# A change to a kernel

A Trainium2 kernel in raw Bass. Each change is traced through the code before it is run; then its result is given, and at the end why.

## The inputs

From the reference program:

~~~python
D_MODEL = 1024
BATCH = 1
SEQ = 512
DEPTH = 1
PLE_DIM = 256
D_FF = 2816
POOL_WIDTH = 512
POOL_WINDOWS = (2, 4, 8, 16)
POOL_GROUPS = len(POOL_WINDOWS)
POOL_GROUP_DIM = POOL_WIDTH // POOL_GROUPS
HEAD_DIM = 64
N_Q_HEADS = 8
N_KV_HEADS = 2
Q_PER_KV = N_Q_HEADS // N_KV_HEADS
ATTN_WIDTH = N_Q_HEADS * HEAD_DIM
KV_WIDTH = N_KV_HEADS * HEAD_DIM
WINDOW = 128
BLOCK = 128
MIX_IN = POOL_WIDTH + ATTN_WIDTH + 2 * KV_WIDTH
MIX_OUT = POOL_WIDTH + ATTN_WIDTH
EPS = 1e-6
NEG_INF = -1e30
kernel_name = "hymba_pool_swa_sink_macaron_ple"
_drawn_inputs = setup_inputs
def setup_inputs(seed: int = 0) -> dict:
    key = jax.random.key(seed)
    ks = jax.random.split(key, 24)
    f32 = jnp.float32
    def w(k, shape, fan_in):
        return jax.random.normal(k, shape, f32) * (fan_in ** -0.5)
    def gain(k, shape):
        return 1.0 + 0.05 * jax.random.normal(k, shape, f32)
    L = DEPTH
    return {
        "x": jax.random.normal(ks[0], (BATCH, SEQ, D_MODEL), f32),
        "p": jax.random.normal(ks[1], (DEPTH, BATCH, SEQ, PLE_DIM), f32),
        "ffn1_norm": gain(ks[2], (L, D_MODEL)),
        "ffn1_w_gate": w(ks[3], (L, D_MODEL, D_FF), D_MODEL),
        "ffn1_w_up": w(ks[4], (L, D_MODEL, D_FF), D_MODEL),
        "ffn1_w_down": w(ks[5], (L, D_FF, D_MODEL), D_FF),
        "mix_norm": gain(ks[6], (L, D_MODEL)),
        "w_in": w(ks[7], (L, D_MODEL, MIX_IN), D_MODEL),
        "pool_w": w(ks[8], (L, POOL_GROUPS, POOL_GROUP_DIM, POOL_GROUP_DIM), POOL_GROUP_DIM),
        "pool_scale": gain(ks[9], (L, POOL_WIDTH)),
        "q_norm": gain(ks[10], (L, HEAD_DIM)),
        "k_norm": gain(ks[11], (L, HEAD_DIM)),
        "attn_sinks": jax.random.normal(ks[12], (L, N_Q_HEADS), f32),
        "pool_out_norm": gain(ks[13], (L, POOL_WIDTH)),
        "attn_out_norm": gain(ks[14], (L, ATTN_WIDTH)),
        "w_out": w(ks[15], (L, MIX_OUT, D_MODEL), MIX_OUT),
        "ffn2_norm": gain(ks[16], (L, D_MODEL)),
        "ffn2_w_gate": w(ks[17], (L, D_MODEL, D_FF), D_MODEL),
        "ffn2_w_up": w(ks[18], (L, D_MODEL, D_FF), D_MODEL),
        "ffn2_w_down": w(ks[19], (L, D_FF, D_MODEL), D_FF),
        "ple_norm": gain(ks[20], (L, D_MODEL)),
        "w_ple_gate": w(ks[21], (L, D_MODEL, D_MODEL), D_MODEL),
        "w_ple_proj": w(ks[22], (L, PLE_DIM, D_MODEL), PLE_DIM),
    }
def setup_inputs(seed=0):
    import zlib
    import numpy as np
    out = dict(_drawn_inputs(seed))
    spreads = {}
    factors = {'attn_sinks': 6.033, 'ffn2_norm': 4.132, 'ple_norm': 8.0}
    for name, (base, spread) in spreads.items():
        noise = np.random.default_rng([zlib.crc32(name.encode()), seed]).standard_normal(out[name].shape)
        drawn = base * np.exp(spread * noise) if base else spread * noise
        out[name] = __import__('jax').numpy.asarray(drawn.astype(out[name].dtype))
    for name, factor in factors.items():
        out[name] = (out[name] * factor).astype(out[name].dtype)
    return out
~~~

## The kernel

This version passes the check below. Parts that the changes do not touch are left out, as marked.

~~~python
from contextlib import ExitStack
import concourse.bass as bass
from concourse import mybir
F32 = mybir.dt.float32
F32R = mybir.dt.float32r
ALU = mybir.AluOpType
ACT = mybir.ActivationFunctionType
P = 128
EPS = 1e-6
NEG = -1e30
POOL_WINDOWS = (2, 4, 8, 16)
SLOTS = 4
CHUNK = 1024
def layer(nc, x, p, ffn1_norm, ffn1_w_gate, ffn1_w_up, ffn1_w_down, mix_norm, w_in, pool_w, pool_scale,
          q_norm, k_norm, attn_sinks, pool_out_norm, attn_out_norm, w_out, ffn2_norm, ffn2_w_gate,
          ffn2_w_up, ffn2_w_down, ple_norm, w_ple_gate, w_ple_proj, out):
    _, S, D = x.shape
    FF = ffn1_w_gate.shape[2]
    HD = q_norm.shape[1]
    NQ = attn_sinks.shape[1]
    KD = D // P
    NB = S // P
    NF = FF // P
    G = len(POOL_WINDOWS)
    QP = NQ // 2
    PAD = max(POOL_WINDOWS)
    HALF = KD // 2
    GAINS = 4 * KD + 2 * G + QP + 2
    GU = 2 * NF
    DH = NF // 2
    FFN = GU + 2 * DH
    FFN1 = 0
    MIX = FFN1 + FFN
    C_K, C_Q, C_V, C_Q3 = MIX, MIX + 1, MIX + 4, MIX + 5
    C_U = MIX + 6
    C_POOLW = C_U + G
    C_WP = C_POOLW + 1
    C_WA = C_WP + HALF
    FFN2 = C_WA + HALF
    PROJ = FFN2 + FFN
    PLE = PROJ + 2
    CHUNKS = PLE + KD
    TWO_PART = {C_Q, C_Q + 1, C_Q + 2, C_Q3} | {C_WA + i for i in range(HALF)}
    QUADS = NF // 2
    def loads_of(slot, c0, quad=0):
        extra = sum(1 for c in TWO_PART if c <= c0 and c % SLOTS == slot)
        return 16 * (c0 // SLOTS + 1 + extra) + 16 * quad
    es = ExitStack()
    with es:
        def sb(name, shape, dt=F32, stack=es):
            return stack.enter_context(nc.sbuf_tensor(name, shape, dt))
        def sem(name):
            return es.enter_context(nc.semaphore(name))
# ... lines 54 to 59 left out
        rstd = sb("rstd", [P, S])
        sumsq = sb("sumsq", [P, S])
# ... lines 62 to 104 left out
        bank = [es.enter_context(nc.psum_tensor(f"bank{i}", [P, S], F32)) for i in range(8)]
# ... lines 106 to 108 left out
        w_hi_done, w_ready, w_used = sem("w_hi_done"), sem("w_ready"), sem("w_used")
# ... lines 110 to 127 left out
        pool_done, pool_hi_done, pool_sq_done, pool_ready, pool_summed = (
            sem("pool_done"), sem("pool_hi_done"), sem("pool_sq_done"), sem("pool_ready"), sem("pool_summed"))
        pool_stat, pool_ln, pool_rstd = sem("pool_stat"), sem("pool_ln"), sem("pool_rstd")
# ... lines 131 to 143 left out
        def f32(ap):
            return ap.bitcast(F32)
        def halves(n):
            return ([4, 5, 6, 7], [0, 1, 2, 3]) if n == 0 else ([0, 1, 2, 3], [4, 5, 6, 7])
        def down_steps(eng, first, step):
            step(0, first % SLOTS, None)
            loops = (DH - 3) // SLOTS
            with eng.Fori(0, loops) as quad:
                for j in range(SLOTS):
                    step(1 + j, (first + 1 + j) % SLOTS, quad)
            for ch in range(1 + SLOTS * loops, DH):
                step(ch, (first + ch) % SLOTS, None)
        @block.sync
        def _(sp):
            def put(c, slot, parts, quad=0):
                if c >= SLOTS:
                    sp.wait_ge(w_ready, c - SLOTS + 1 + SLOTS * quad)
                for dst, src in parts:
                    sp.dma_start(dst, src).then_inc(raw_loaded[slot], 16)
            def ring(slot, cols, a):
                return raw[:, slot, 0:cols].rearrange("p (k c) -> p k c", k=a)
            def gate_up(c, slot, w, f, quad=0):
                put(c, slot, [(ring(slot, CHUNK, KD),
                               w[0].rearrange("(k p) c -> p k c", p=P)[:, :, bass.ts(f, P)])], quad)
# ... lines 168 to 177 left out
                    def step(ch, slot, quad):
                        q = 0 if quad is None else quad
                        put(first + ch, slot, [(ring(slot, CHUNK, 2),
                                                wd[:, bass.ds((q * SLOTS + ch) * 2, 2),
                                                   half * HALF * P:(half + 1) * HALF * P])], q)
                    down_steps(sp, first, step)
            def first_ring(c, w, quad, j):
                sp.wait_ge(w_ready, (quad - 1) * SLOTS + c + 1)
                sp.dma_start(ring(c, CHUNK, KD), w[0].rearrange("(k p) c -> p k c", p=P)[
                    :, :, bass.ts(quad * 2 + j // 2, P)]).then_inc(raw_loaded[c], 16)
            x_v = x[0].rearrange("(b p) c -> p b c", p=P)
            W = D // 4
            def load_x(i):
                sp.dma_start(x_nat[:, :, i * W:(i + 1) * W], x_v[:, :, i * W:(i + 1) * W]).then_inc(x_loaded[i], 16)
# ... lines 192 to 218 left out
            def load_in(c, col):
                put(c, c % SLOTS, [(ring(c % SLOTS, CHUNK, KD), w_in_v[:, :, col:col + P])])
            def load_q(c, t):
                put(c, c % SLOTS, [(ring(c % SLOTS, CHUNK, KD)[:, :, g * HD:(g + 1) * HD],
                                    w_in_v[:, :, o_q + (g * QP + t) * HD:o_q + (g * QP + t + 1) * HD])
                                   for g in range(2)])
# ... lines 225 to 259 left out
        def _(pool):
            pool.memset(ident[:], 0.0).then_inc(pool_consts, 1)
            pool.wait_ge(pool_consts, 1)
            pool.affine_select(out=ident[:], in_=ident[:], compare_op=ALU.not_equal, fill=1.0, base=0,
                               pattern=[[-1, P]], channel_multiplier=1).then_inc(ident_ready, 1)
            def lo_of(slot, count):
                pool.wait_ge(w_hi_done, count)
                pool.tensor_tensor(w_lo[:, slot, :], raw[:, slot, :], f32(w_hi[:, slot, :]),
                                   ALU.subtract).then_inc(w_ready, 1)
            for c in range(SLOTS):
                lo_of(c, c + 1)
            pool.memset(mask[:], 0.0).then_inc(pool_consts, 1)
            pool.wait_ge(pool_consts, 2)
            pool.affine_select(out=mask[:, 0, :], in_=mask[:, 0, :], compare_op=ALU.is_gt, fill=NEG, base=0,
                               pattern=[[1, P]], channel_multiplier=-1).then_inc(pool_consts, 1)
# ... lines 275 to 280 left out
            for i in range(G):
                w = POOL_WINDOWS[G - 1 - i]
                pool.wait_ge(u_scaled, i + 1)
                if i:
                    pool.wait_ge(d_made, i)
                width, src = 1, win[:, i % 2, :]
                while width < w:
                    dst = win[:, 2 + (width.bit_length() - 1) % 2, :]
                    ins = pool.tensor_tensor(dst[:, PAD:], src[:, PAD:], src[:, PAD - width:PAD + S - width], ALU.add)
                    width, src = 2 * width, dst
                    if width < w:
                        steps += 1
                        ins.then_inc(win_step, 1)
                        pool.wait_ge(win_step, steps)
                ins.then_inc(win_summed, 1)
                lo_of(i, C_POOLW + i + 1)
            with pool.Fori(C_POOLW // SLOTS + 1, CHUNKS // SLOTS) as quad:
                for slot in range(SLOTS):
                    lo_of(slot, quad * SLOTS + slot + 1)
            for c in range(CHUNKS // SLOTS * SLOTS, CHUNKS):
                lo_of(c % SLOTS, c + 1)
        @block.scalar
        def _(act):
            def split(c, slot=None, quad=0):
                slot = c % SLOTS if slot is None else slot
                act.wait_ge(raw_loaded[slot], loads_of(slot, c, quad))
                if c >= SLOTS:
                    act.wait_ge(w_used, c - SLOTS + 1 + SLOTS * quad)
                nc.scalar.activation(w_hi[:, slot, :], raw[:, slot, :], ACT.Copy).then_inc(w_hi_done, 1)
            def h_round(ph, d):
                act.wait_ge(x_ready, ph * KD + d + 1)
                if ph == 2 and d == HALF:
                    act.wait_ge(w_used, C_WA + HALF)
                if ph == 2 and d == 0:
                    act.wait_ge(w_used, C_WP + HALF)
                nc.scalar.activation(h_hi[:, d, :], x_t[:, d, :], ACT.Copy,
                                     scale=gain[:, ph * KD + d:ph * KD + d + 1]).then_inc(h_hi_done, 1)
            def h_square(ph, d):
                act.wait_ge(x_ready, ph * KD + d + 1)
                if d == 0:
                    if ph == 2:
                        act.wait_ge(pool_stat, 1)
                    nc.scalar.activation(sumsq[:], x_t[:, 0, :], ACT.Square).then_inc(sq_done, 1)
                    return
                if d >= 3:
                    act.wait_ge(sumsq_added, ph * (KD - 1) + d - 2)
                nc.scalar.activation(tmp[:, 2 + d % 2, :], x_t[:, d, :], ACT.Square).then_inc(sq_done, 1)
            def rsqrt(dst, src, n, ln_sem, ln_count, out_sem):
                nc.scalar.activation(dst, src, ACT.Ln, scale=1.0 / n, bias=eps[:, 0:1]).then_inc(ln_sem, 1)
                act.wait_ge(ln_sem, ln_count)
                nc.scalar.activation(dst, dst, ACT.Exp, scale=-0.5).then_inc(out_sem, 1)
            def rstd_of(ph, b):
                act.wait_ge(stat_done, ph + 1)
                rsqrt(rstd[:], bank[b][:], D, ln_done, ph + 1, rstd_ready)
            def swiglu(n, f, quad=0):
                count = n * NF + f + 1 + 2 * quad
                act.wait_ge(gate_scaled, count)
                nc.scalar.activation(tmp[:, 2 * (f % 2), :], tmp[:, 2 * (f % 2), :], ACT.Silu).then_inc(silu_done, 1)
                act.wait_ge(act_made, count)
                nc.scalar.activation(act_hi[:, f + 2 * quad, :], tmp[:, 2 * (f % 2) + 1, :],
                                     ACT.Copy).then_inc(act_hi_done, 1)
            def ffn_scalar(n, c0):
                with act.Fori(1, QUADS) as quad:
                    for j in range(SLOTS):
                        slot = (c0 + j) % SLOTS
                        act.wait_ge(raw_loaded[slot], loads_of(slot, c0 + j, quad))
                        act.wait_ge(w_used, (quad - 1) * SLOTS + c0 + j + 1)
                        nc.scalar.activation(w_hi[:, slot, :], raw[:, slot, :], ACT.Copy).then_inc(w_hi_done, 1)
                        if j in (1, 3):
# ... lines 350 to 402 left out
            def qk_square(i):
                act.wait_ge(qk_scaled, i + 1)
                if i >= 3:
                    act.wait_ge(head_ms_done, i - 2)
                nc.scalar.activation(qk_sq[i % 3], qk[i], ACT.Square).then_inc(qk_sq_done, 1)
            def head_rsqrt(i):
                act.wait_ge(head_ms_done, i + 1)
                if i >= 2:
                    act.wait_ge(qk_normed, i - 1)
                rsqrt(head_rstd[:, i % 2, :], bank[(0, 3)[i % 2]][:], HD, head_ln_done, i + 1, head_rstd_ready)
            def qk_round(i):
                act.wait_ge(qk_normed, i + 1)
                if i == 0:
                    act.wait_ge(kz_zeroed, 4)
                    for g in range(2):
                        rows = slice(g * HD, (g + 1) * HD)
                        nc.scalar.activation(kz_hi[rows, g, :], qk[0][rows], ACT.Copy).then_inc(qk_hi_done, 1)
                else:
                    nc.scalar.activation(q_hi[:, i - 1, :], qk[i], ACT.Copy).then_inc(qk_hi_done, 1)
            def d_round(i):
                act.wait_ge(d_made, i + 1)
                nc.scalar.activation(d_hi[:, i, :], head_rstd[:, 1, :], ACT.Copy).then_inc(d_hi_done, 1)
            def softmax(b):
                act.wait_ge(max_ready, b + 1)
                nc.scalar.activation(small[:, b % 2, 3, :], small[:, b % 2, 2, :], ACT.Exp).then_inc(exp_done, 1)
                lo = P if b == 0 else 0
                for n in range(NQ):
                    nc.scalar.activation(probs[:, b % 2, n, lo:], probs[:, b % 2, n, lo:], ACT.Exp,
                                         bias=small[:, b % 2, 1, n:n + 1],
                                         accum_out=small[:, b % 2, 4, n:n + 1]).then_inc(exp_done, 1)
            def pr_round(b):
                for i, slot in enumerate((1, 3) if b == 0 else range(4)):
                    act.wait_ge(pr_turned, (0 if b == 0 else 4 * b - 2) + i + 1)
                    nc.scalar.activation(pr_hi[:, slot, :], bank[slot][:], ACT.Copy).then_inc(pr_hi_done, 1)
            def y_round(b):
                for g in range(2):
                    rows = slice(g * HD, (g + 1) * HD)
                    act.wait_ge(y_made, 2 * b + g + 1)
                    if b:
                        act.wait_ge(y_summed, b)
                    nc.scalar.activation(tmp[rows, 2, :], bank[4 + g][rows], ACT.Square).then_inc(y_sq_done, 1)
                act.wait_ge(y_made, 2 * b + 2)
                nc.scalar.activation(h_hi[:, G:, b * P:(b + 1) * P], tmp[:, 1, :].rearrange("p (t q) -> p t q", t=QP),
                                     ACT.Copy).then_inc(y_hi_done, 1)
            def pool_round(i):
                g = G - 1 - i
                if i < G - 1:
                    act.wait_ge(pool_done, i + 1)
                else:
                    act.wait_ge(w_used, C_POOLW + 1)
                src = bank[6 + i % 2][:]
                nc.scalar.activation(h_hi[:, g, :], src, ACT.Copy, scale=gain_pool[:, g:g + 1]).then_inc(pool_hi_done, 1)
                if i == 0:
                    act.wait_ge(u_scaled, G)
                if i > 1:
                    act.wait_ge(pool_summed, i - 1)
                nc.scalar.activation(sumsq[:] if i == 0 else rstd[:], src, ACT.Square,
                                     scale=gain[:, 4 * KD + g:4 * KD + g + 1]).then_inc(pool_sq_done, 1)
            qk_square(0)
            split(C_U)
# ... lines 463 to 475 left out
            head_rsqrt(3)
            qk_round(3)
            act.wait_ge(v_turned, 1)
            nc.scalar.activation(v_hi[:].rearrange("p b c -> p (b c)"), bank[1][:], ACT.Copy).then_inc(v_hi_done, 1)
            head_rsqrt(4)
            qk_round(4)
            split(C_POOLW)
            softmax(0)
            split(C_WP)
            softmax(1)
            d_round(0)
            pr_round(0)
            split(C_WP + 1)
            d_round(1)
            softmax(2)
            y_round(0)
            pr_round(1)
            pool_round(0)
            d_round(2)
            split(C_WP + 2)
            softmax(3)
            y_round(1)
            d_round(3)
            pool_round(1)
            pr_round(2)
            pool_round(2)
            pool_round(3)
            split(C_WP + 3)
            act.wait_ge(pool_stat, 1)
            rsqrt(head_rstd[:, 0, :], bank[6][:], G * P, pool_ln, 1, pool_rstd)
            y_round(2)
            split(C_WA)
            pr_round(3)
            split(C_WA + 1)
            y_round(3)
            split(C_WA + 2)
            split(C_WA + 3)
            act.wait_ge(y_stat, 1)
            rsqrt(head_rstd[:, 1, :], bank[7][:], NQ * HD, y_ln, 1, y_rstd)
            split(FFN2)
            for d in range(HALF):
                h_round(2, d)
                h_square(2, d)
# ... lines 519 to 529 left out
            for half in range(2):
                act.wait_ge(w_used, PROJ + half + 1)
                for b in range(NB):
                    nc.scalar.activation(proj[:, b, half * S:(half + 1) * S], bank[4 * half + b][:],
# ... lines 534 to 540 left out
            for half in range(2):
                for b in range(NB):
                    if b < NB - 1:
                        act.wait_ge(gate_tok, half * (NB - 1) + b + 1)
                    else:
                        act.wait_ge(w_used, PLE + (half + 1) * HALF)
                    if half:
                        act.wait_ge(out_ready, b + 1)
# ... lines 549 to 551 left out
        def _(dve):
            chained = [0]
            def link(ins):
                chained[0] += 1
                ins.then_inc(dve_chain, 1)
                dve.wait_ge(dve_chain, chained[0])
            def h_rest(ph, d):
                dve.wait_ge(h_hi_done, ph * KD + d + 1)
                nc.vector.scalar_tensor_tensor(h_lo[:, d, :], x_t[:, d, :], gain[:, ph * KD + d:ph * KD + d + 1],
                                               f32(h_hi[:, d, :]), ALU.mult, ALU.subtract).then_inc(h_ready, 1)
            def h_add(ph, d):
                if d == 0:
                    return
                dve.wait_ge(sq_done, ph * KD + d + 1)
                if d > 1:
                    dve.wait_ge(sumsq_added, ph * (KD - 1) + d - 1)
                nc.vector.tensor_tensor(sumsq[:], sumsq[:], tmp[:, 2 + d % 2, :], ALU.add).then_inc(sumsq_added, 1)
            def ffn_vector(n, c0):
                dve.wait_ge(rstd_ready, 2 * n + 1)
                dve.wait_ge(sumsq_added, (2 * n + 1) * (KD - 1))
                def tile(f, quad=0, first=False):
# ... lines 573 to 575 left out
                    gb, ub = (bank[4 * n + 2 * (f % 2) + i] for i in range(2))
                    dve.wait_ge(w_used, c0 + 2 * f + 1 + SLOTS * quad)
                    if not first:
                        dve.wait_ge(act_ready, count - 2)
                    nc.vector.tensor_tensor(a, gb[:], rstd[:], ALU.mult).then_inc(gate_scaled, 1)
                    dve.wait_ge(w_used, c0 + 2 * f + 2 + SLOTS * quad)
                    dve.wait_ge(silu_done, count)
                    nc.vector.tensor_tensor(t, ub[:], a, ALU.mult).then_inc(act_made, 1)
# ... lines 584 to 592 left out
                for half, banks in enumerate(halves(n)):
                    last = c0 + GU + (half + 1) * DH
                    for i in range(HALF):
# ... lines 596 to 598 left out
                        else:
                            dve.wait_ge(w_used, last)
                        if half == 0 and i == 0:
                            dve.wait_ge(act_ready, (n + 1) * NF)
# ... lines 603 to 621 left out
            def later_gains():
                dve.wait_ge(gain_turned, 2)
                link(nc.vector.tensor_copy(gain[:, KD:], bank[7][:, KD:GAINS]))
                nc.vector.scalar_tensor_tensor(gain_qk[:], gain[:, GAINS - 2:GAINS - 1], HD ** -0.5, gain[:, GAINS - 1:GAINS], ALU.mult, ALU.mult)\
                    .then_inc(gain_ready, 1)
                nc.vector.tensor_tensor(gain_pool[:], gain[:, 4 * KD:4 * KD + G], gain[:, 4 * KD + G:4 * KD + 2 * G],
                                        ALU.mult).then_inc(gain_ready, 1)
                dve.wait_ge(sinks_loaded, 16)
                nc.vector.tensor_copy(sink[:].rearrange("p (t g) -> p g t", g=2),
                                      sink_in[:].rearrange("p (g t) -> p g t", g=2)).then_inc(gain_ready, 1)
# ... lines 632 to 654 left out
            ffn_vector(0, FFN1)
            dve.wait_ge(w_used, MIX)
            for t in (kz_hi, kz_lo):
                nc.vector.memset(f32(t[0:HD, 1, :]), 0.0).then_inc(kz_zeroed, 1)
# ... lines 659 to 661 left out
            def qk_scale(i):
                if i < 4:
                    dve.wait_ge(w_used, C_K + i + 1)
                    src = bank[4 + i]
                else:
                    dve.wait_ge(w_used, C_Q3 + 1)
                    src = bank[2]
                nc.vector.tensor_tensor(qk[i], src[:], rstd[:], ALU.mult).then_inc(qk_scaled, 1)
            def qk_norm(i):
                dve.wait_ge(head_rstd_ready, i + 1)
                dve.wait_ge(qk_scaled, i + 1)
                r = head_rstd[:, i % 2, :]
                if i == 0:
                    nc.vector.scalar_tensor_tensor(qk[0], qk[0], gain_qk[:, 0:1], r, ALU.mult, ALU.mult)\
                        .then_inc(qk_normed, 1)
                    dve.wait_ge(qk_hi_done, 2)
                    dve.wait_ge(kz_zeroed, 4)
                    for g in range(2):
                        rows = slice(g * HD, (g + 1) * HD)
                        nc.vector.tensor_tensor(kz_lo[rows, g, :], qk[0][rows], f32(kz_hi[rows, g, :]), ALU.subtract)\
                            .then_inc(qk_ready, 1)
                else:
                    nc.vector.tensor_tensor(qk[i], qk[i], r, ALU.mult).then_inc(qk_normed, 1)
                    dve.wait_ge(qk_hi_done, 2 + i)
                    nc.vector.tensor_tensor(q_lo[:, i - 1, :], qk[i], f32(q_hi[:, i - 1, :]), ALU.subtract)\
                        .then_inc(qk_ready, 1)
            def u_scale(i):
                dve.wait_ge(w_used, C_U + i + 1)
                if i > 1:
                    dve.wait_ge(d_made, i - 1)
                nc.vector.tensor_tensor(win[:, i % 2, PAD:], bank[4 + i][:], rstd[:], ALU.mult).then_inc(u_scaled, 1)
            def d_make(i):
                w = POOL_WINDOWS[G - 1 - i]
                u, total = win[:, i % 2, :], win[:, 2 + (w.bit_length() - 2) % 2, :]
                dve.wait_ge(win_summed, i + 1)
                d = head_rstd[:, 1, :]
                if i:
                    dve.wait_ge(d_ready, i)
                link(nc.vector.scalar_tensor_tensor(d, total[:, PAD:], 1.0 / w, u[:, PAD:], ALU.mult, ALU.subtract))
                head = total[:, PAD:PAD + w]
                link(nc.vector.tensor_tensor(head, head, inv_count[:, 0:w], ALU.mult))
                nc.vector.tensor_tensor(d[:, 0:w], head, u[:, PAD:PAD + w], ALU.subtract).then_inc(d_made, 1)
            def d_rest(i):
                dve.wait_ge(d_hi_done, i + 1)
                dve.wait_ge(d_made, i + 1)
                nc.vector.tensor_tensor(d_lo[:, i, :], head_rstd[:, 1, :], f32(d_hi[:, i, :]), ALU.subtract)\
                    .then_inc(d_ready, 1)
            def row_max(b):
                if b == 0:
                    dve.wait_ge(qk_ready, 6)
                elif b > 1:
                    dve.wait_ge(p_normed, b - 1)
                sm = small[:, b % 2]
                lo = P if b == 0 else 0
                for n in range(NQ):
                    if n % 2 == 0:
                        dve.wait_ge(s_done, QP * b + n // 2 + 1)
                    nc.vector.tensor_tensor_reduce(
                        out=probs[:, b % 2, n, lo:], in0=bank[n // 2][:, (n % 2) * 2 * P + lo:(n % 2 + 1) * 2 * P],
                        in1=mask[:].rearrange("p a k -> p (a k)")[:, lo:], scale=1.0, scalar=-3.0e38,
                        op0=ALU.add, op1=ALU.max, accum_out=sm[:, 0, n:n + 1]).then_inc(s_taken, 1)
                dve.wait_ge(s_taken, NQ * (b + 1))
                link(nc.vector.tensor_tensor(sm[:, 5, :], sm[:, 0, :], sink[:], ALU.max))
                link(nc.vector.tensor_scalar(sm[:, 1, :], sm[:, 5, :], -1.0, None, ALU.mult))
                nc.vector.tensor_tensor(sm[:, 2, :], sink[:], sm[:, 5, :], ALU.subtract).then_inc(max_ready, 1)
            def normalise(b):
                lo = P if b == 0 else 0
                dve.wait_ge(exp_done, (NQ + 1) * (b + 1))
                sm = small[:, b % 2]
                link(nc.vector.tensor_tensor(sm[:, 6, :], sm[:, 4, :], sm[:, 3, :], ALU.add))
                link(nc.vector.reciprocal(sm[:, 7, :], sm[:, 6, :]))
                pb = probs[:, b % 2, :, lo:]
                nc.vector.tensor_tensor(pb, pb, sm[:, 7, :].unsqueeze(2).broadcast_to([P, NQ, 2 * P - lo]),
                                        ALU.mult).then_inc(p_normed, 1)
            def pr_rest(b):
                base = 0 if b == 0 else 4 * b - 2
                for i, slot in enumerate((1, 3) if b == 0 else range(4)):
                    dve.wait_ge(pr_hi_done, base + i + 1)
                    nc.vector.tensor_tensor(pr_lo[:, slot, :], bank[slot][:], f32(pr_hi[:, slot, :]), ALU.subtract)\
                        .then_inc(pr_ready, 1)
            def y_rest(b):
                if b:
                    dve.wait_ge(y_ready, b)
                for g in range(2):
                    rows = slice(g * HD, (g + 1) * HD)
                    dve.wait_ge(pv_done, 2 * b + g + 1)
                    nc.vector.tensor_tensor(
                        tmp[rows, 1, :].rearrange("p (t q) -> p t q", t=QP),
                        bank[4 + g][rows].rearrange("p (t q) -> p t q", t=QP),
                        gain[rows, 5 * KD:5 * KD + QP].unsqueeze(2).broadcast_to([HD, QP, P]), ALU.mult)\
                        .then_inc(y_made, 1)
                dve.wait_ge(y_hi_done, b + 1)
                dve.wait_ge(y_made, 2 * b + 2)
                nc.vector.tensor_tensor(h_lo[:, G:, b * P:(b + 1) * P], tmp[:, 1, :].rearrange("p (t q) -> p t q", t=QP),
                                        f32(h_hi[:, G:, b * P:(b + 1) * P]), ALU.subtract).then_inc(y_ready, 1)
                dve.wait_ge(y_sq_done, 2 * b + 2)
                nc.vector.tensor_reduce(tmp[:, 3, b * P:(b + 1) * P], tmp[:, 2, :].rearrange("p (t q) -> p q t", t=QP),
                                        mybir.AxisListType.X, ALU.add).then_inc(y_summed, 1)
            def wp_add(d):
                if d % 2 == 0:
                    dve.wait_ge(wp_even, d // 2 + 1)
                else:
                    dve.wait_ge(w_used, C_WP + d // 2 + 1)
                dve.wait_ge(pool_rstd, 1)
                if d:
                    dve.wait_ge(wp_added, d)
                link(nc.vector.tensor_tensor(tmp[:, 0, :], bank[6 + (d + 1) % 2][:], head_rstd[:, 0, :], ALU.mult))
                nc.vector.tensor_tensor(x_t[:, d, :], x_t[:, d, :], tmp[:, 0, :], ALU.add).then_inc(wp_added, 1)
            def pool_rest(i):
                g = G - 1 - i
                dve.wait_ge(pool_sq_done, i + 1)
                nc.vector.scalar_tensor_tensor(h_lo[:, g, :], bank[6 + i % 2][:], gain_pool[:, g:g + 1],
                                               f32(h_hi[:, g, :]), ALU.mult, ALU.subtract).then_inc(pool_ready, 1)
                if i:
                    if i > 1:
                        dve.wait_ge(pool_summed, i - 1)
                    nc.vector.tensor_tensor(sumsq[:], sumsq[:], rstd[:], ALU.add).then_inc(pool_summed, 1)
            for i in range(4):
                qk_scale(i)
            qk_norm(0)
            dve.wait_ge(w_used, C_V + 1)
            nc.vector.tensor_tensor(tmp[:, 0, :], bank[1][:], rstd[:], ALU.mult).then_inc(v_scaled, 1)
            qk_norm(1)
            qk_norm(2)
            qk_scale(4)
            qk_norm(3)
            u_scale(0)
            dve.wait_ge(v_hi_done, 1)
            nc.vector.tensor_tensor(v_lo[:].rearrange("p b c -> p (b c)"), bank[1][:],
                                    f32(v_hi[:].rearrange("p b c -> p (b c)")), ALU.subtract).then_inc(v_ready, 1)
            qk_norm(4)
            u_scale(1)
            row_max(0)
            row_max(1)
            normalise(0)
            d_make(0)
            u_scale(2)
            d_rest(0)
            pr_rest(0)
            normalise(1)
            d_make(1)
            row_max(2)
            u_scale(3)
            d_rest(1)
            y_rest(0)
            d_make(2)
            pr_rest(1)
            pool_rest(0)
            normalise(2)
            row_max(3)
            d_rest(2)
            d_make(3)
            y_rest(1)
            d_rest(3)
            pool_rest(1)
            pr_rest(2)
            normalise(3)
            pool_rest(2)
            pool_rest(3)
            y_rest(2)
            wp_add(0)
            wp_add(1)
            pr_rest(3)
            wp_add(2)
            wp_add(3)
            y_rest(3)
            wp_add(4)
            wp_add(5)
            wp_add(6)
            wp_add(7)
            for d in range(KD):
                if d % 2 == 0:
                    dve.wait_ge(wa_even, d // 2 + 1)
                else:
                    dve.wait_ge(w_used, C_WA + d // 2 + 1)
                dve.wait_ge(y_rstd, 1)
                dve.wait_ge(wp_added, KD)
                link(nc.vector.tensor_tensor(tmp[:, d % 2, :], bank[d % 4][:], head_rstd[:, 1, :], ALU.mult))
                nc.vector.tensor_tensor(x_t[:, d, :], x_t[:, d, :], tmp[:, d % 2, :], ALU.add).then_inc(x_ready, 1)
                dve.wait_ge(x_ready, 2 * KD + d + 1)
                if 1 <= d <= HALF:
# ... lines 843 to 849 left out
            for half in range(2):
                for b in range(NB):
# ... lines 852 to 855 left out
                    dve.wait_ge(x_back, half * NB + b + 1)
                    nc.vector.tensor_tensor(o, o, bank[4 + b][:], ALU.add).then_inc(out_ready, 1)
        @block.tensor
        def _(pe):
            def product(dst, a_hi, a_lo, b_hi, b_lo, first, last):
                nc.tensor.matmul(dst, a_hi, b_hi, start=first, stop=False)
                nc.tensor.matmul(dst, a_hi, b_lo, start=False, stop=False)
                return nc.tensor.matmul(dst, a_lo, b_hi, start=False, stop=last)
            def from_chunk(dst, slot, col, b_hi, b_lo, first, last):
                return product(dst, w_hi[:, slot, col:col + P], w_lo[:, slot, col:col + P], b_hi, b_lo, first, last)
            def from_h(dst, slot, k_from, k_to):
                for k in range(k_from, k_to):
                    ins = from_chunk(dst, slot, k * P, h_hi[:, k, :], h_lo[:, k, :], k == 0, k == KD - 1)
                return ins
            def turn(dst, src, rows=P):
                return nc.tensor.transpose(dst, src, ident[0:rows, 0:rows])
            def stat(ph, b):
                pe.wait_ge(sumsq_added, (ph + 1) * (KD - 1))
                nc.tensor.matmul(bank[b][:], ones[:], sumsq[:], start=True, stop=True).then_inc(stat_done, 1)
            def opening(ph, c0, banks, stat_bank):
                for lower in (True, False):
                    for j in range(SLOTS):
# ... lines 878 to 884 left out
                        if not lower:
                            ins.then_inc(w_used, 1)
                            if j == 0:
                                stat(ph, stat_bank)
            def ffn_tensor(n, c0):
                gu = [4 * n + i for i in range(4)]
                with pe.Fori(1, QUADS) as quad:
                    for j in range(SLOTS):
                        slot = (c0 + j) % SLOTS
                        pe.wait_ge(w_ready, quad * SLOTS + c0 + j + 1)
                        pe.wait_ge((gate_scaled, act_made)[j % 2], quad * 2 + n * NF + j // 2 - 1)
                        from_h(bank[gu[j]][:], slot, 0, KD).then_inc(w_used, 1)
                for half, banks in enumerate(halves(n)):
                    first = c0 + GU + half * DH
# ... lines 899 to 906 left out
                    def step(ch, slot, quad):
# ... lines 908 to 915 left out
                        for kk, i in order:
# ... lines 917 to 919 left out
                            if last and kk == 1 and i < HALF - 1:
                                ins.then_inc(down_done, 1)
                        ins.then_inc(w_used, 1)
                    down_steps(pe, first, step)
            pe.wait_ge(ident_ready, 1)
            def turn_x(d):
                if d % 2 == 0:
                    pe.wait_ge(x_loaded[d // 2], 16)
                if d == 3:
                    pe.wait_ge(gain1_ready, 1)
                if d >= 4:
                    pe.wait_ge(x_ready, d - 3)
                for b in range(NB):
                    ins = turn(bank[4 + d % 4][:, b * P:(b + 1) * P], x_nat[:, b, d * P:(d + 1) * P])
                ins.then_inc(x_turned, 1)
# ... lines 935 to 969 left out
            def in_chunk(c, b):
                pe.wait_ge(w_ready, c + 1)
                from_h(bank[b][:], c % SLOTS, 0, KD).then_inc(w_used, 1)
            def half_chunk(c, b, half):
                pe.wait_ge(w_ready, c + 1)
                ins = from_h(bank[b][:], c % SLOTS, half * HALF, (half + 1) * HALF)
                if half:
                    ins.then_inc(w_used, 1)
            def head_ms(i):
                pe.wait_ge(qk_sq_done, i + 1)
                if i >= 2:
                    pe.wait_ge(head_ln_done, i - 1)
                else:
                    pe.wait_ge(rstd_ready, 2)
                nc.tensor.matmul(bank[(0, 3)[i % 2]][:], head_ones[:], qk_sq[i % 3], start=True, stop=True)\
                    .then_inc(head_ms_done, 1)
            def scores(b):
                pe.wait_ge(qk_ready, 6)
                if b == 0:
                    pe.wait_ge(head_ln_done, 1 + QP)
                    pe.wait_ge(v_ready, 1)
                for t in range(QP):
                    if b:
                        pe.wait_ge(s_taken, NQ * (b - 1) + 2 * t + 2)
                        if b > 1:
                            pe.wait_ge(pr_ready, 4 * (b - 1) - 2)
                    lo, width = (P, P) if b == 0 else (0, 2 * P)
                    key = max(b - 1, 0) * P
                    q = slice(b * P, (b + 1) * P)
                    dst = bank[t][:].rearrange("p (g k) -> p g k", g=2)[:, :, lo:]
                    product(dst, q_hi[:, t, q], q_lo[:, t, q], kz_hi[:, :, key:key + width],
                            kz_lo[:, :, key:key + width], True, True).then_inc(s_done, 1)
            def turn_probs(b):
                pe.wait_ge(p_normed, b + 1)
                pe.wait_ge(s_taken, NQ * min(b + 2, NB))
                for g in range(2):
                    for kb in range(1 if b == 0 else 0, 2):
                        for t in range(QP):
                            ins = turn(bank[2 * g + kb][:, t * P:(t + 1) * P],
                                       probs[:, b % 2, 2 * t + g, kb * P:(kb + 1) * P])
                        ins.then_inc(pr_turned, 1)
            def values(b):
                if b:
                    pe.wait_ge(y_sq_done, 2 * b)
                    pe.wait_ge(y_made, 2 * b)
                else:
                    pe.wait_ge(u_scaled, 2)
                base = 0 if b == 0 else 4 * b - 2
                kbs = range(1 if b == 0 else 0, 2)
                for g in range(2):
                    pe.wait_ge(pr_ready, base + (g + 1) * len(kbs))
                    for kb in kbs:
                        ins = product(bank[4 + g][:], v_hi[:, b - 1 + kb, :], v_lo[:, b - 1 + kb, :],
                                      pr_hi[:, 2 * g + kb, :], pr_lo[:, 2 * g + kb, :], kb == kbs[0], kb == 1)
                    ins.then_inc(pv_done, 1)
            def wp(d):
                c = C_WP + d // 2
                pe.wait_ge(w_ready, c + 1)
                if d >= 2:
                    pe.wait_ge(wp_added, d - 1)
                elif d == 1:
                    pe.wait_ge(pool_rstd, 1)
                else:
                    pe.wait_ge(pool_ready, G)
                for k in range(G):
                    ins = from_chunk(bank[6 + (d + 1) % 2][:], c % SLOTS, (2 * k + d % 2) * P, h_hi[:, k, :], h_lo[:, k, :],
                                     k == 0, k == G - 1)
                ins.then_inc((wp_even, w_used)[d % 2], 1)
            def pool_map(i):
                pe.wait_ge(w_ready, C_POOLW + 1)
                pe.wait_ge(d_ready, i + 1)
                if i < 2:
                    pe.wait_ge(u_scaled, 3 + i)
                else:
                    pe.wait_ge(pool_ready, i - 1)
                from_chunk(bank[6 + i % 2][:], C_POOLW % SLOTS, (G - 1 - i) * P, d_hi[:, i, :], d_lo[:, i, :],
                           True, True).then_inc(pool_done if i < G - 1 else w_used, 1)
            head_ms(0)
            in_chunk(C_V, 1)
# ... lines 1049 to 1056 left out
                ins = turn(bank[1][:, b * P:(b + 1) * P], tmp[:, 0, b * P:(b + 1) * P])
            ins.then_inc(v_turned, 1)
            head_ms(4)
            pe.wait_ge(qk_scaled, 2)
            in_chunk(C_U + 1, 5)
            scores(0)
            pe.wait_ge(qk_scaled, 3)
            half_chunk(C_U + 2, 6, 0)
            scores(1)
            half_chunk(C_U + 2, 6, 1)
            turn_probs(0)
            pe.wait_ge(qk_scaled, 4)
            half_chunk(C_U + 3, 7, 0)
            scores(2)
            values(0)
            half_chunk(C_U + 3, 7, 1)
            pool_map(0)
            turn_probs(1)
            pool_map(1)
            scores(3)
            values(1)
            pool_map(2)
            turn_probs(2)
            pool_map(3)
            values(2)
            pe.wait_ge(pool_summed, G - 1)
            pe.wait_ge(pool_ready, G - 1)
            nc.tensor.matmul(bank[6][:], ones[:], sumsq[:], start=True, stop=True).then_inc(pool_stat, 1)
            wp(0)
            wp(1)
            turn_probs(3)
            wp(2)
            wp(3)
            values(3)
            wp(4)
            wp(5)
            wp(6)
            wp(7)
            for d in range(KD):
                c = C_WA + d // 2
                if d == 0:
                    pe.wait_ge(y_ready, NB)
                pe.wait_ge(w_ready, c + 1)
                if d >= 4:
                    pe.wait_ge(x_ready, 2 * KD + d - 3)
                for k in range(QP):
                    ins = from_chunk(bank[d % 4][:], c % SLOTS, (2 * k + d % 2) * P, h_hi[:, G + k, :],
                                     h_lo[:, G + k, :], k == 0, k == QP - 1)
                ins.then_inc((wa_even, w_used)[d % 2], 1)
                if d == 1:
                    pe.wait_ge(y_summed, NB)
# ... lines 1108 to 1112 left out
            for half in range(2):
# ... lines 1114 to 1116 left out
                for b in range(NB):
                    tok = slice(b * P, (b + 1) * P)
                    for k in range(2):
                        ins = product(bank[4 * half + b][:], pt_hi[:, k, tok], pt_lo[:, k, tok],
                                      w_hi[:, slot, k * S:(k + 1) * S], w_lo[:, slot, k * S:(k + 1) * S],
                                      k == 0, k == 1)
                ins.then_inc(w_used, 1)
            def ple_chunk(half, i):
                c = PLE + half * HALF + i
                slot = c % SLOTS
                pe.wait_ge(w_ready, c + 1)
                for b in range(NB):
# ... lines 1129 to 1140 left out
                    if i == HALF - 1 and b < NB - 1:
                        ins.then_inc(gate_tok, 1)
                ins.then_inc(w_used, 1)
            def x_to_tokens(half):
                for b in range(NB):
                    if half:
                        pe.wait_ge(out_ready, b + 1)
                    for d in range(HALF):
                        ins = turn(bank[4 + b][:, d * P:(d + 1) * P], x_t[:, half * HALF + d, b * P:(b + 1) * P])
                    ins.then_inc(x_back, 1)
# ... lines 1151 to 1166 left out
_INPUTS = ["x", "p", "ffn1_norm", "ffn1_w_gate", "ffn1_w_up", "ffn1_w_down", "mix_norm", "w_in", "pool_w",
           "pool_scale", "q_norm", "k_norm", "attn_sinks", "pool_out_norm", "attn_out_norm", "w_out", "ffn2_norm",
           "ffn2_w_gate", "ffn2_w_up", "ffn2_w_down", "ple_norm", "w_ple_gate", "w_ple_proj"]
def kernel(**inputs):
# ... lines 1171 to 1175 left out
    for name in _INPUTS:
        a = np.ascontiguousarray(inputs[name])
        arrays["in_" + name] = a
        args.append(nc.dram_tensor("in_" + name, a.shape, mybir.dt.from_np(a.dtype), kind="ExternalInput").ap())
    shape = arrays["in_x"].shape
    args.append(nc.dram_tensor("out_x", shape, F32, kind="ExternalOutput").ap())
# ... lines 1182 to 1185 left out
~~~

## The check

Each version is built for the chip and then run in the instruction-level simulator with its race detector on. The run must end, and the outputs must be finite and agree with the reference within bounds. A version can fail by a data race, a semaphore race, a deadlock, NaN or inf, wrong values, a read of memory that it has not written, or a refusal by the build. The simulator fills memory that was never written with NaN and refuses most reads of bytes that still belong to an earlier tile.

## Change 1, to the kernel above

~~~diff
--- before.py
+++ after.py
@@ -294,6 +294,11 @@
                         pool.wait_ge(win_step, steps)
                 ins.then_inc(win_summed, 1)
                 lo_of(i, C_POOLW + i + 1)
+            for i in range(1, G):
+                pool.wait_ge(pool_sq_done, i + 1)
+                if i > 1:
+                    pool.wait_ge(pool_summed, i - 1)
+                pool.tensor_tensor(sumsq[:], sumsq[:], rstd[:], ALU.add).then_inc(pool_summed, 1)
             with pool.Fori(C_POOLW // SLOTS + 1, CHUNKS // SLOTS) as quad:
                 for slot in range(SLOTS):
                     lo_of(slot, quad * SLOTS + slot + 1)
@@ -442,6 +447,8 @@
                         act.wait_ge(y_summed, b)
                     nc.scalar.activation(tmp[rows, 2, :], bank[4 + g][rows], ACT.Square).then_inc(y_sq_done, 1)
                 act.wait_ge(y_made, 2 * b + 2)
+                if b == 0:
+                    act.wait_ge(w_used, C_U + G)
                 nc.scalar.activation(h_hi[:, G:, b * P:(b + 1) * P], tmp[:, 1, :].rearrange("p (t q) -> p t q", t=QP),
                                      ACT.Copy).then_inc(y_hi_done, 1)
             def pool_round(i):
@@ -488,18 +495,18 @@
             split(C_WP + 1)
             d_round(1)
             softmax(2)
+            pr_round(1)
+            d_round(2)
             y_round(0)
-            pr_round(1)
             pool_round(0)
-            d_round(2)
-            split(C_WP + 2)
-            softmax(3)
-            y_round(1)
             d_round(3)
             pool_round(1)
+            split(C_WP + 2)
+            y_round(1)
             pr_round(2)
             pool_round(2)
             pool_round(3)
+            softmax(3)
             split(C_WP + 3)
             act.wait_ge(pool_stat, 1)
             rsqrt(head_rstd[:, 0, :], bank[6][:], G * P, pool_ln, 1, pool_rstd)
@@ -739,7 +746,7 @@
                     dve.wait_ge(pr_hi_done, base + i + 1)
                     nc.vector.tensor_tensor(pr_lo[:, slot, :], bank[slot][:], f32(pr_hi[:, slot, :]), ALU.subtract)\
                         .then_inc(pr_ready, 1)
-            def y_rest(b):
+            def y_gain(b):
                 if b:
                     dve.wait_ge(y_ready, b)
                 for g in range(2):
@@ -750,6 +757,7 @@
                         bank[4 + g][rows].rearrange("p (t q) -> p t q", t=QP),
                         gain[rows, 5 * KD:5 * KD + QP].unsqueeze(2).broadcast_to([HD, QP, P]), ALU.mult)\
                         .then_inc(y_made, 1)
+            def y_rest(b):
                 dve.wait_ge(y_hi_done, b + 1)
                 dve.wait_ge(y_made, 2 * b + 2)
                 nc.vector.tensor_tensor(h_lo[:, G:, b * P:(b + 1) * P], tmp[:, 1, :].rearrange("p (t q) -> p t q", t=QP),
@@ -772,10 +780,6 @@
                 dve.wait_ge(pool_sq_done, i + 1)
                 nc.vector.scalar_tensor_tensor(h_lo[:, g, :], bank[6 + i % 2][:], gain_pool[:, g:g + 1],
                                                f32(h_hi[:, g, :]), ALU.mult, ALU.subtract).then_inc(pool_ready, 1)
-                if i:
-                    if i > 1:
-                        dve.wait_ge(pool_summed, i - 1)
-                    nc.vector.tensor_tensor(sumsq[:], sumsq[:], rstd[:], ALU.add).then_inc(pool_summed, 1)
             for i in range(4):
                 qk_scale(i)
             qk_norm(0)
@@ -801,28 +805,32 @@
             normalise(1)
             d_make(1)
             row_max(2)
+            d_rest(1)
+            y_gain(0)
+            d_make(2)
             u_scale(3)
-            d_rest(1)
+            pr_rest(1)
+            d_rest(2)
+            normalise(2)
+            d_make(3)
+            pool_rest(0)
+            d_rest(3)
+            row_max(3)
+            pool_rest(1)
             y_rest(0)
-            d_make(2)
-            pr_rest(1)
-            pool_rest(0)
-            normalise(2)
-            row_max(3)
-            d_rest(2)
-            d_make(3)
-            y_rest(1)
-            d_rest(3)
-            pool_rest(1)
+            y_gain(1)
             pr_rest(2)
-            normalise(3)
             pool_rest(2)
             pool_rest(3)
-            y_rest(2)
+            y_rest(1)
+            normalise(3)
+            y_gain(2)
             wp_add(0)
             wp_add(1)
+            y_rest(2)
             pr_rest(3)
             wp_add(2)
+            y_gain(3)
             wp_add(3)
             y_rest(3)
             wp_add(4)
@@ -1069,25 +1077,24 @@
             half_chunk(C_U + 3, 7, 0)
             scores(2)
             values(0)
-            half_chunk(C_U + 3, 7, 1)
             pool_map(0)
             turn_probs(1)
+            half_chunk(C_U + 3, 7, 1)
+            scores(3)
             pool_map(1)
-            scores(3)
             values(1)
+            turn_probs(2)
             pool_map(2)
-            turn_probs(2)
             pool_map(3)
             values(2)
             pe.wait_ge(pool_summed, G - 1)
-            pe.wait_ge(pool_ready, G - 1)
             nc.tensor.matmul(bank[6][:], ones[:], sumsq[:], start=True, stop=True).then_inc(pool_stat, 1)
             wp(0)
             wp(1)
             turn_probs(3)
             wp(2)
+            values(3)
             wp(3)
-            values(3)
             wp(4)
             wp(5)
             wp(6)
~~~

### Trace

1. The diff, in order.
 - Pool: after the window loop, three adds `sumsq += rstd`, waiting on `pool_sq_done` and `pool_summed`, incrementing `pool_summed`.
 - `y_round`: for b = 0 a wait `w_used >= C_U + G` before the write of `h_hi[:, G:]`.
 - Scalar: `pr_round(1)`, `d_round(2)`, `d_round(3)`, `pool_round(1)`, `split(C_WP + 2)`, `softmax(3)` reordered.
 - Vector: `y_rest` split into `y_gain` (banks 4, 5 to `tmp[:, 1]`, `y_made`) and `y_rest`.
 - `pool_rest`: the `sumsq` add goes, with its `pool_summed` wait and increment.
 - Vector call order changed.
 - Tensor: `half_chunk(C_U + 3, 7, 1)`, `scores(3)`, `turn_probs(2)`, `values(3)` moved; `pe.wait_ge(pool_ready, G - 1)` removed before the matmul into `bank[6]`.

2. Constants: NF = 22, GU = 44, DH = 11, FFN = 66, so MIX = 66, C_U = 72, C_POOLW = 76, C_WP = 77, C_WA = 81. Slots: chunk 76 in 0, 77 in 1, 78 in 2, 79 in 3, 80 in 0.

3. Pool adds: operands legal? `sumsq` and `rstd` are [128, 512] SBUF tensors, and GpSimd add takes two SBUF inputs. i = 1 waits `pool_sq_done >= 2`, so `pool_round(0)` has written `sumsq` and `pool_round(1)` has written `rstd`. i = 2 waits 3 squares and `pool_summed >= 1`; i = 3 waits 4 and 2. `pool_round(2)` and `(3)` keep `act.wait_ge(pool_summed, i - 1)` before overwriting `rstd`. Older readers of `rstd` end with `u_scale(3)`, covered by `act.wait_ge(u_scaled, G)` at i = 0. These bytes are ordered.

4. Does Pool reach the adds in time? Last window trip: `lo_of(3, C_POOLW + 4)` waits `w_hi_done >= 80`, the split of chunk 79, `split(C_WP + 2)`. Scalar now does this after `pool_round(1)`; it waits `w_used >= 76`, given by `half_chunk(C_U + 3, 7, 1)`. `pool_round(2)`, the first user of `pool_summed`, comes later on Scalar. No cycle there. The window sum for i = 3 precedes `lo_of(3)`, so `d_make(3)` is not held by it.

5. `y_round(0)`: `values(0)` now precedes the second half of chunk 75, which reads `h_hi[:, 4:8]`. The new wait `w_used >= 76` covers the write; `y_rest(0)` writes `h_lo[:, G:]` only after `y_hi_done >= 1`, which follows it. `pool_round(0)` writes `h_hi[:, 3]`, read by half 0; `pool_done >= 1` comes from a later matmul, and the Trainium skill's tensor-engine page says matmuls complete in program order. Covered.

6. Deadlock, first stretch. `scores(2)` needs `pr_ready >= 2` (`pr_rest(0)`), which Vector issues before `row_max(2)`. `pool_map(0)` needs `d_ready >= 1` and `u_scaled >= 3`, both earlier on Vector. `turn_probs(1)` needs `p_normed >= 2` and `s_taken >= 24`: `normalise(1)`, `row_max(2)`. Vector then does `d_rest(1)` (`d_round(1)` precedes `softmax(2)`), `y_gain(0)`, `d_make(2)` (`win_summed >= 3`, `d_ready >= 2`). `u_scale(3)` needs `w_used >= 76`, after `turn_probs(1)`. `pr_round(1)` and `d_round(2)` run on Scalar in the same order as `pr_rest(1)` and `d_rest(2)` need them.

7. Middle stretch. `scores(3)` needs `pr_ready >= 6` and `s_taken` up to 24: met. `pool_map(1)` needs `u_scaled >= 4`, `d_ready >= 2`. `values(1)` needs `y_sq_done >= 2`; `y_round(0)` precedes `pool_round(0)`. `turn_probs(2)` needs `s_taken >= 32`: `row_max(3)` follows `pool_rest(0)` and `d_rest(3)`, needing `pool_round(0)` and `d_round(3)`, both earlier on Scalar than `pool_round(1)`. `pool_rest(1)`, `y_rest(0)`, `y_gain(1)` proceed; `y_round(1)` then finds `y_made` 4 and `y_summed` 1.

8. Last stretch. `pool_map(2)` needs `pool_ready >= 1`, `pool_map(3)` needs 2. `softmax(3)` finds `max_ready` 4, then `normalise(3)` gets 36 exponentials. `split(C_WP + 3)` needs `w_used >= 77`, `pool_map(3)`. `values(3)` needs `pr_ready` 14 and `y_made` 6: `pr_round(3)` follows `split(C_WA)`, which needs `w_used >= 78`, `wp(1)`, earlier on Tensor. `y_gain(3)` follows `wp_add(2)`, whose `wp(2)` precedes `values(3)`. Nothing waits in a ring.

9. `tmp[:, 1]` between `y_gain(b)` and `y_rest(b)`: `wp_add` uses only `tmp[:, 0]`, and `y_gain(b)` waits `y_ready >= b`. `pr_hi` slots: `turn_probs(2)` is issued after `values(1)`, and `turn_probs(3)` after `values(2)`. `probs[:, 1]`: `scores(3)` follows `turn_probs(1)`. All held.

10. The removed `pool_ready` wait: what protects `bank[6]` at `nc.tensor.matmul(bank[6][:], ones[:], sumsq[:], ...)`? Its last content is `pool_map(2)`, i = 2, `bank[6 + 2 % 2]`. Two engines read it: Scalar in `pool_round(2)` and Vector in `pool_rest(2)`, `nc.vector.scalar_tensor_tensor(h_lo[:, g, :], bank[6 + i % 2][:], ...)`, which raises `pool_ready` to 3.

11. Before the matmul Tensor now waits only `pool_summed >= 3`. That count used to come from Vector after `pool_rest(3)`; now it is Pool's add i = 3. Its chain is `pool_sq_done >= 4` and `pool_summed >= 2`, that is `pool_round(3)` and, before it, `pool_round(2)`. Scalar's reads are ordered, but nothing in this chain waits on Vector's `pool_rest(2)`.

12. Does another Tensor wait cover it? `pool_map(3)` waits `pool_ready >= 2`, that is `pool_rest(1)`. `values(2)` waits `pr_ready >= 10`, `pr_rest(2)`, which is directly before `pool_rest(2)` on Vector and so does not cover it. Its `y_made >= 4` is `y_gain(1)`, earlier still. `pool_round(3)` waits `w_used >= 77` and `pool_summed >= 2`; neither involves `pool_ready >= 3`. `wp(0)` waits `pool_ready >= G`, but it is issued after the matmul.

13. So Tensor's write of `bank[6]` and Vector's read in `pool_rest(2)` have no order between them, in the same bank and all quadrants. The Trainium skill's PSUM page calls simultaneous access by two engines to one bank and quadrant a collision. The read usually starts at `pool_sq_done` 3 and may finish first in time, but no semaphore requires it.

14. The remaining places: `bank[7]` is overwritten by `wp(0)` only after `pool_ready >= 4`, and `wp(1)` rewrites bank 6 after `pool_rstd` and, on Tensor, after `wp(0)`'s wait. `pool_summed` has one incrementing engine, in chained order, so no semaphore race appears. Lines of the ring loads are left out in part; nothing in the finding rests on them.

15. Forecast: the run should reach its end without a cycle, and values would probably come out right on a typical timing, but the race detector should report the unordered access to `bank[6]` between the pool statistic matmul and `pool_rest(2)`.

Verdict before the run: it fails with a data race (chance of passing: 5 in 100).

### Result

The version failed with a data race.

~~~text
PsumBankConflict: PSUM bank conflict (core 0): PE WRITE(bank6) and the earlier DVE READ(bank6) both use PSUM bank 6, partitions 0-31, and nothing orders them: the earlier instruction is DVE instruction #295 and engine PE is only synchronized with DVE instructions through #294.
Prior Instruction I-1902 : DVE TensorScalarPtr wait:S[pool_sq_done]>=3 out=[dt.float32r@h_lo_set+512:[[4096, 128], [1, 512]]] in=[dt.float32@bank6_set:[[512, 128], [1, 512]], dt.float32@gain_pool_set+1:[[4, 128], [1, 1]], dt.float32@h_hi_set+512:[[4096, 128], [1, 512]]] op0=AluOpType.mult reverse0=False op1=AluOpType.subtract reverse1=False apply_transpose=False is_tensor_scalar_addr=False is_scalar_tensor_tensor=True is_tensor_tensor_scan=False negate_second_output=False  update:S[pool_ready]++1
Current Instruction I-3605 :  PE Matmult wait:S[pool_summed]>=3 out=[dt.float32@bank6_set:[[512, 128], [1, 512]]] in=[dt.float32@sumsq_set:[[512, 128], [1, 512]], dt.float32@ones_set:[[128, 128], [1, 128]]] start_tensor_calc=True stop_tensor_calc=True tile_size=(128, 128) tile_position=(0, 0)  update:S[pool_stat]++1
~~~

## Trying a fix

Steps 10 to 13 found this fault. I-3605 is the `ones`/`sumsq` matmul, waiting only for `pool_summed` 3. I-1902, waiting for `pool_sq_done` 3, is `pool_rest(2)`, DVE #295. The deleted `pe.wait_ge(pool_ready, G - 1)` supplied the missing order.

~~~diff
--- before.py
+++ after.py
@@ -1089,4 +1089,5 @@
             values(2)
             pe.wait_ge(pool_summed, G - 1)
+            pe.wait_ge(pool_ready, G - 1)
             nc.tensor.matmul(bank[6][:], ones[:], sumsq[:], start=True, stop=True).then_inc(pool_stat, 1)
             wp(0)
~~~

`pool_ready` reaches 3 only when `pool_rest(2)` completes, so its read of `bank[6]` precedes the statistic matmul. That Vector call needs only `pool_round(2)` and earlier Vector work, none waiting for `pool_stat`, so no cycle appears. `wp(0)` already covers `bank[7]` with count 4. The remaining risk is a hidden second fault in the large reordering; recounting the printed waits shows none. Chance of passing: 90 in 100.

The patched version passed the check.

The pass confirms that ordering `pool_rest(2)` before the statistic matmul removes the reported conflict and makes no deadlock; the patched version was not run on a chip. The wait cures the fault and keeps the new call order. It gives up only that matmul's overlap with `pool_rest(2)`. Pool's add for i = 3 could instead wait for `pool_ready` 3, at the price of holding that add and Pool's work behind it; that form was not run.

## Why change 1 failed

The Trainium skill's PSUM page decides it: two engines on one bank and quadrant at once collide. By that page a chip can return an error and wrong read data; an early matmul would also spoil `h_lo`. Before the change the read was ordered twice: by the deleted wait, and because `pool_summed` got its third increment from Vector, from the last instruction of the old `pool_rest(3)`, which is issued after `pool_rest(2)`.

The trace in hindsight. The forecast was right. Steps 10 to 12 decided it: they separate `pool_summed` 3 from `pool_rest(2)` and rule out `pool_map(3)`, `values(2)` and the too-late wait in `wp(0)`. In step 5 the word "now" is wrong: `values(0)` preceded the second half of chunk 75 before the change too. What changed is that Vector's `y_gain(0)` no longer comes after `u_scale(3)`, whose wait on `w_used` used to cover the write. In step 11 the third count of `pool_summed` came from inside the old `pool_rest(3)`, not after it; the finding is the same. Step 13's "usually starts at `pool_sq_done` 3 and may finish first" is a timing guess that the finding does not need. The patched version, with this order of calls and one wait added, ended with agreeing values in the simulator, which agrees with what steps 4 to 8 find on deadlock and steps 5 and 9 on ordering.

To carry over. When work that increments a semaphore moves to another engine, list every access that the old engine's program order put before that increment. Check each against the waits that remain, above all when a wait beside it is deleted in the same edit.
